# A change to a kernel

A Trainium2 kernel in Tile for eight cores. Each change is traced through the code before it is run; then its result is given, and at the end why.

## The inputs

From the reference program:

~~~python
D_MODEL = 1024
BATCH = 1
SEQ = 1024
DEPTH = 1
SB_HEADS = 8
SB_HEAD_DIM = 64
SB_WIDTH = SB_HEADS * SB_HEAD_DIM
SB_QBLOCK = 128
DN_HEADS = 8
DN_KEY_DIM = 64
DN_VAL_DIM = 128
DN_QK_WIDTH = DN_HEADS * DN_KEY_DIM
DN_V_WIDTH = DN_HEADS * DN_VAL_DIM
DN_CONV_CH = 2 * DN_QK_WIDTH + DN_V_WIDTH
DN_CONV_WIDTH = 4
DN_CHUNK = 64
D_FF = 2816
FFN_CONV_WIDTH = 3
NORM_EPS = 1e-6
L2_EPS = 1e-6
IN_SIZES = (3 * SB_WIDTH, DN_CONV_CH, DN_V_WIDTH, DN_HEADS, DN_HEADS, 2 * D_MODEL)
IN_WIDTH = int(sum(IN_SIZES))
IN_SPLITS = tuple(int(s) for s in np.cumsum(IN_SIZES)[:-1])
kernel_name = "hybrid_stickbreak_gdn_convffn_block"
_drawn_inputs = setup_float32
def setup_float32(seed: int = 0) -> dict:
    key = jax.random.key(0)
    ks = jax.random.split(key, 24)
    f32 = jnp.float32
    nrm = lambda k, shape, fan_in: jax.random.normal(k, shape, f32) * (fan_in ** -0.5)
    gain = lambda k, shape: 1.0 + 0.02 * jax.random.normal(k, shape, f32)
    x = jax.random.normal(ks[0], (BATCH, SEQ, D_MODEL), f32)
    c = jax.random.normal(ks[1], (BATCH, D_MODEL), f32)
    w_ada = nrm(ks[2], (DEPTH, D_MODEL, 6 * D_MODEL), D_MODEL)
    b_ada = 0.02 * jax.random.normal(ks[3], (DEPTH, 6 * D_MODEL), f32)
    norm1_w = gain(ks[4], (DEPTH, D_MODEL))
    w_in = nrm(ks[5], (DEPTH, D_MODEL, IN_WIDTH), D_MODEL)
    dn_conv_w = nrm(ks[6], (DEPTH, DN_CONV_WIDTH, DN_CONV_CH), DN_CONV_WIDTH)
    dn_A_log = jnp.log(jax.random.uniform(ks[7], (DEPTH, DN_HEADS), f32, 1.0, 16.0))
    dt = jnp.exp(jax.random.uniform(ks[8], (DEPTH, DN_HEADS), f32, jnp.log(0.001), jnp.log(0.1)))
    dn_dt_bias = dt + jnp.log(-jnp.expm1(-dt))
    dn_norm_w = gain(ks[9], (DEPTH, DN_VAL_DIM))
    w_proj_sb = nrm(ks[10], (DEPTH, SB_WIDTH, D_MODEL), SB_WIDTH)
    w_proj_dn = nrm(ks[11], (DEPTH, DN_V_WIDTH, D_MODEL), DN_V_WIDTH)
    w_out = nrm(ks[12], (DEPTH, D_MODEL, D_MODEL), D_MODEL)
    norm2_w = gain(ks[13], (DEPTH, D_MODEL))
    w_ffn_in = nrm(ks[14], (DEPTH, D_MODEL, 2 * D_FF), D_MODEL)
    ffn_conv_w = nrm(ks[15], (DEPTH, FFN_CONV_WIDTH, 2 * D_FF), FFN_CONV_WIDTH)
    ffn_conv_b = 0.02 * jax.random.normal(ks[16], (DEPTH, 2 * D_FF), f32)
    w_ffn_out = nrm(ks[17], (DEPTH, D_FF, D_MODEL), D_FF)
    final_norm_w = gain(ks[18], (D_MODEL,))
    return {"x": x, "c": c, "w_ada": w_ada, "b_ada": b_ada, "norm1_w": norm1_w, "w_in": w_in,
            "dn_conv_w": dn_conv_w, "dn_A_log": dn_A_log, "dn_dt_bias": dn_dt_bias,
            "dn_norm_w": dn_norm_w, "w_proj_sb": w_proj_sb, "w_proj_dn": w_proj_dn, "w_out": w_out,
            "norm2_w": norm2_w, "w_ffn_in": w_ffn_in, "ffn_conv_w": ffn_conv_w,
            "ffn_conv_b": ffn_conv_b, "w_ffn_out": w_ffn_out, "final_norm_w": final_norm_w}
def setup_float32(seed=0):
    import zlib
    import numpy as np
    out = dict(_drawn_inputs(seed))
    spreads = {}
    factors = {'norm1_w': 4.805,
     'dn_norm_w': 8.0,
     'norm2_w': 12.351,
     'ffn_conv_b': 15.165,
     'final_norm_w': 8.489}
    for name, (base, spread) in spreads.items():
        noise = np.random.default_rng([zlib.crc32(name.encode()), seed]).standard_normal(out[name].shape)
        drawn = base * np.exp(spread * noise) if base else spread * noise
        out[name] = __import__('jax').numpy.asarray(drawn.astype(out[name].dtype))
    for name, factor in factors.items():
        out[name] = (out[name] * factor).astype(out[name].dtype)
    return out
def setup_inputs():
    return {k: jnp.asarray(v).astype(jnp.bfloat16) for k, v in setup_float32(0).items()}
~~~

## The kernel

This version passes the check below.

~~~python
import numpy as np
import concourse.bass as bass
from concourse import mybir
BF = mybir.dt.bfloat16
F32 = mybir.dt.float32
I32 = mybir.dt.int32
ALU = mybir.AluOpType
ACT = mybir.ActivationFunctionType
AX = mybir.AxisListType
RG = [list(range(8))]
ALLAX = ("core_a", "core_b", "hbm")
NEG = -1.0e30
DBG = None
def input_shard_spec():
    return {
        "c": (None, ALLAX),
        "w_ada": (None, ALLAX, None),
        "dn_A_log": (None, ALLAX),
        "dn_dt_bias": (None, ALLAX),
    }
def _consts():
    p = np.arange(128)[:, None]
    f = np.arange(128)[None, :]
    same = (p // 64) == (f // 64)
    c = {}
    c["ident"] = (p == f) * 1.0
    c["sbmask"] = np.where(p < f, 0.0, NEG)
    c["negU"] = np.where(p >= f, -1.0, 0.0)
    c["negones"] = -np.ones((128, 128))
    c["decmask"] = np.where(same & (p <= f), 0.0, NEG)
    b16 = (p // 16) == (f // 16)
    c["nbd16T"] = np.where(b16 & (p < f), -1.0, 0.0)
    c["nbd16"] = np.where(b16 & (p > f), -1.0, 0.0)
    c["nM1"] = np.where(((p // 32) == (f // 32)) & (p // 16 > f // 16), -1.0, 0.0)
    c["nM2"] = np.where(((p // 64) == (f // 64)) & (p // 32 > f // 32), -1.0, 0.0)
    bfc = np.concatenate([c[k] for k in BFC], axis=1)
    fc = {}
    fc["TT"] = np.where(same & (p <= f), 1.0, 0.0)
    fc["BO"] = same * 1.0
    fc["nBO"] = same * -1.0
    fc["CA"] = (p < 64) * np.ones((1, 128))
    fc["CB"] = (p >= 64) * np.ones((1, 128))
    f32c = np.concatenate([fc[k] for k in FC], axis=1)
    return bfc.astype(np.float32), f32c.astype(np.float32)
SLOT = {'AT': 0, 'A1': 1, 'N1': 8, 'N2': 9, 'IAT': 2, 'A2': 3, 'A2T': 4, 'P1T': 5, 'A4': 0, 'A4T': 1, 'P2T': 2, 'A8': 3, 'X0T': 4, 'X0': 5, 'Y1': 0, 'X1T': 1, 'X1': 2, 'Y2': 3}
BFC = ["ident", "sbmask", "negU", "negones", "decmask", "nbd16T", "nbd16", "nM1", "nM2"]
FC = ["TT", "BO", "nBO", "CA", "CB"]
def kernel(tc, ins, outs):
    import ml_dtypes
    nc = tc.nc
    V, S, G, T, SP = nc.vector, nc.scalar, nc.gpsimd, nc.tensor, nc.sync
    pid = nc.partition_id()
    bfc_np, f32c_np = _consts()
    bft = nc.inline_tensor(bfc_np.astype(ml_dtypes.bfloat16), name="bf_consts")
    f32t = nc.inline_tensor(f32c_np, name="f32_consts")
    with tc.sbuf_pool(name="sb", bufs=1) as sb, \
            tc.psum_pool(name="ps", bufs=4) as ps1, \
            tc.psum_pool(name="pq", bufs=2) as ps2:
        cur = [sb]
        def t(name, shape, dt=BF, tag=None, pool=None):
            return (pool or cur[0]).tile(shape, dt, name=name, tag=tag or name)
        def p1(shape=(128, 512), dt=F32):
            return ps1.tile(list(shape), dt, name="p1", tag="p1")
        def p2(shape=(128, 1024), dt=F32):
            return ps2.tile(list(shape), dt, name="p2", tag="p2")
        def tt(eng, out, a, b, op):
            return eng.tensor_tensor(out, a, b, op=op)
        def rsqrt(name, x, n, scale, eps):
            a = t(name + "_a", [128, n], F32)
            y = t(name + "_y", [128, n], F32)
            w = t(name + "_w", [128, n], F32)
            V.tensor_scalar(a[:], x, float(scale), float(eps), op0=ALU.mult, op1=ALU.add)
            V.tensor_scalar(y[:].bitcast(I32), a[:].bitcast(I32), 1, None, op0=ALU.logical_shift_right)
            V.tensor_scalar(y[:].bitcast(I32), y[:].bitcast(I32), -1.0, float(0x5F3759DF), op0=ALU.mult, op1=ALU.add)
            for _ in range(3):
                tt(V, w[:], y[:], y[:], ALU.mult)
                tt(V, w[:], w[:], a[:], ALU.mult)
                V.tensor_scalar(w[:], w[:], -0.5, 1.5, op0=ALU.mult, op1=ALU.add)
                tt(V, y[:], y[:], w[:], ALU.mult)
            return y
        def exchange(out, in_, **pat):
            with tc.collective(replica_groups=RG, shared_outs=[out], sems=1) as cc:
                (recv,) = cc.sems
                inc = cc.remote_dma_broadcast_einops(out, in_, remote_sem=recv, **pat)
                cc.wait_inc(recv, inc, acquire=[out])
        cvec = t("cvec", [128, 1])
        SP.dma_start(out=cvec[:], in_=ins["c"][0, :].unsqueeze(1))
        xall = t("xall", [128, 8, 1024], tag="bigA")
        xr = ins["x"][0].rearrange("(t p) d -> p t d", p=128)
        wada = t("wada", [128, 6144], tag="bigC")
        S.dma_start(out=wada[:, 0:2048], in_=ins["w_ada"][0, :, 0:2048])
        SP.dma_start(out=xall[:, 0:2, :], in_=xr[:, 0:2, :])
        SP.dma_start(out=xall[:, 2:4, :], in_=xr[:, 2:4, :])
        cb = t("cb", [128, len(BFC) * 128])
        S.dma_start(out=cb[:], in_=bft[:])
        C = {k: cb[:, i * 128:(i + 1) * 128] for i, k in enumerate(BFC)}
        SP.dma_start(out=xall[:, 4:6, :], in_=xr[:, 4:6, :])
        SP.dma_start(out=xall[:, 6:8, :], in_=xr[:, 6:8, :])
        rows = t("rows", [128, 128])
        G.memset(rows[:], 0.0)
        G.dma_start(out=rows[0:48, :], in_=ins["b_ada"][0].rearrange("(b p) -> b p", p=128))
        G.dma_start(out=rows[48:56, :], in_=ins["norm1_w"][0].rearrange("(b p) -> b p", p=128))
        G.dma_start(out=rows[56:64, :], in_=ins["norm2_w"][0].rearrange("(b p) -> b p", p=128))
        cw = ins["dn_conv_w"][0]
        SP.dma_start(out=rows[88:92, 0:64], in_=cw[:, bass.ds(pid * 64, 64)])
        SP.dma_start(out=rows[88:92, 64:128], in_=cw[:, bass.ds(pid * 64 + 512, 64)])
        SP.dma_start(out=rows[92:96, :], in_=cw[:, bass.ds(pid * 128 + 1024, 128)])
        fcw = ins["ffn_conv_w"][0]
        fcb = ins["ffn_conv_b"]
        for gu in range(2):
            for m in range(3):
                w = 128 if m < 2 else 96
                off = pid * 352 + (gu * 2816 + m * 128)
                r = gu * 3 + m
                SP.dma_start(out=rows[70 + 3 * r:73 + 3 * r, 0:w], in_=fcw[:, bass.ds(off, w)])
                SP.dma_start(out=rows[64 + r:65 + r, 0:w], in_=fcb[:, bass.ds(off, w)])
        wi = ins["w_in"][0].rearrange("(k p) n -> p k n", p=128)
        wgqk = t("wgqk", [128, 8, 128])
        wgv = t("wgv", [128, 8, 128])
        wsqk = t("wsqk", [128, 8, 128])
        wtok = t("wtok", [128, 8, 464], tag="wmid")
        SP.dma_start(out=wgqk[:, :, 0:64], in_=wi[:, :, bass.ds(pid * 64 + 1536, 64)])
        SP.dma_start(out=wgqk[:, :, 64:128], in_=wi[:, :, bass.ds(pid * 64 + 2048, 64)])
        SP.dma_start(out=wgv[:], in_=wi[:, :, bass.ds(pid * 128 + 2560, 128)])
        SP.dma_start(out=wsqk[:, :, 0:64], in_=wi[:, :, bass.ds(pid * 64, 64)])
        SP.dma_start(out=wsqk[:, :, 64:128], in_=wi[:, :, bass.ds(pid * 64 + 512, 64)])
        SP.dma_start(out=wtok[:, :, 0:128], in_=wi[:, :, bass.ds(pid * 128 + 4624, 128)])
        SP.dma_start(out=wtok[:, :, 128:256], in_=wi[:, :, bass.ds(pid * 128 + 5648, 128)])
        SP.dma_start(out=wtok[:, :, 256:384], in_=wi[:, :, bass.ds(pid * 128 + 3584, 128)])
        SP.dma_start(out=wtok[:, :, 384:448], in_=wi[:, :, bass.ds(pid * 64 + 1024, 64)])
        SP.dma_start(out=wtok[:, :, 448:464], in_=wi[:, :, 4608:4624])
        fc = t("fc", [128, len(FC) * 128], F32)
        G.dma_start(out=fc[:], in_=f32t[:])
        F = {k: fc[:, i * 128:(i + 1) * 128] for i, k in enumerate(FC)}
        SP.dma_start(out=wada[:, 2048:6144], in_=ins["w_ada"][0, :, 2048:6144])
        adt = t("adt", [128, 2])
        SP.dma_start(out=adt[:, 0:1], in_=ins["dn_A_log"][0:1, 0:1].partition_broadcast(128))
        SP.dma_start(out=adt[:, 1:2], in_=ins["dn_dt_bias"][0:1, 0:1].partition_broadcast(128))
        dnw = t("dnw", [128, 128])
        SP.dma_start(out=dnw[:], in_=ins["dn_norm_w"][0, :].partition_broadcast(128))
        fnw = t("fnw", [128, 1024])
        SP.dma_start(out=fnw[:], in_=ins["final_norm_w"][:].partition_broadcast(128))
        xown = t("xown", [128, 1024])
        SP.dma_start(out=xown[:], in_=ins["x"][0][bass.ds(pid * 128, 128), :])
        wpsb = t("wpsb", [128, 4, 1024])
        for i in range(2):
            SP.dma_start(out=wpsb[i * 64:i * 64 + 64], in_=ins["w_proj_sb"][0, i * 256:(i + 1) * 256, :].rearrange("(r p) d -> p r d", p=64))
        wpdn = t("wpdn", [128, 8, 1024])
        SP.dma_start(out=wpdn[:], in_=ins["w_proj_dn"][0].rearrange("(r p) d -> p r d", p=128))
        ident = C["ident"]
        rowsT_ps = p1((128, 128), BF)
        T.transpose(rowsT_ps[:], rows[:], ident)
        rowsT = t("rowsT", [128, 128], F32)
        V.tensor_copy(rowsT[:], rowsT_ps[:])
        bada, n1w, n2w = rowsT[:, 0:48], rowsT[:, 48:56], rowsT[:, 56:64]
        fbias, fconv, dconv = rowsT[:, 64:70], rowsT[:, 70:88], rowsT[:, 88:96]
        cact = t("cact", [128, 1])
        S.activation(cact[:], cvec[:], ACT.Silu)
        mod = t("mod", [128, 48], F32)
        for part, (b0, b1) in enumerate(((0, 16), (16, 48))):
            n = b1 - b0
            mp = p1((128, n))
            for b in range(b0, b1):
                T.matmul(mp[:, b - b0:b - b0 + 1], lhsT=wada[:, b * 128:(b + 1) * 128], rhs=cact[:], start=True, stop=True)
            msend = t(f"msend{part}", [128, n], F32)
            V.tensor_copy(msend[:], mp[:])
            mrecv = t(f"mrecv{part}", [128, 8, n], F32)
            exchange(mrecv[:], msend[:], repeat="R p b -> S p R b")
            V.tensor_reduce(mod[:, b0:b1], mrecv[:].rearrange("p r b -> p b r"), axis=AX.X, op=ALU.add)
            tt(V, mod[:, b0:b1], mod[:, b0:b1], bada[:, b0:b1], ALU.add)
        sc1 = t("sc1", [128, 8], F32)
        V.scalar_tensor_tensor(sc1[:], mod[:, 8:16], 1.0, n1w, op0=ALU.add, op1=ALU.mult)
        sh1 = mod[:, 0:8]
        sc2 = t("sc2", [128, 8], F32)
        V.scalar_tensor_tensor(sc2[:], mod[:, 32:40], 1.0, n2w, op0=ALU.add, op1=ALU.mult)
        sh2 = mod[:, 24:32]
        ssq = t("ssq", [128, 8], F32)
        sq_s = t("sq_s", [128, 1024])
        sq_v = t("sq_v", [128, 1024])
        xn = xall
        hT = t("hT", [128, 8, 1024], tag="bigB")
        for half in range(2):
            for i in range(4):
                tl = half * 4 + i
                if i % 2 == 0:
                    S.activation(sq_s[:], xall[:, tl, :], ACT.Square, accum_out=ssq[:, tl:tl + 1])
                else:
                    V.tensor_tensor_reduce(sq_v[:], xall[:, tl, :], xall[:, tl, :], 1.0, 0.0, ALU.mult, ALU.add, ssq[:, tl:tl + 1])
            rst = rsqrt(f"rst{half}", ssq[:, half * 4:half * 4 + 4], 4, 1.0 / 1024, 1e-6)
            for i in range(4):
                tl = half * 4 + i
                V.tensor_scalar(xn[:, tl, :], xall[:, tl, :], rst[:, i:i + 1], None, op0=ALU.mult)
            for k in range(8):
                tp = p1((128, 512), BF)
                for i in range(4):
                    T.transpose(tp[:, i * 128:(i + 1) * 128], xn[:, half * 4 + i, k * 128:(k + 1) * 128], ident)
                dst = hT[:, k, half * 512:(half + 1) * 512]
                if k % 2 == 0:
                    V.tensor_scalar(dst, tp[:], sc1[:, k:k + 1], sh1[:, k:k + 1], op0=ALU.mult, op1=ALU.add)
                else:
                    S.activation(dst, tp[:], ACT.Identity, bias=sh1[:, k:k + 1], scale=sc1[:, k:k + 1])
        mid_cm = tc.sbuf_pool(name="mid", bufs=1)
        cur[0] = mid_cm.__enter__()
        dnd = t("dnd", [128, 8, 128])
        for j in range(8):
            G.tensor_scalar(dnd[:, j, :], ident, dconv[:, j:j + 1], 1.0, op0=ALU.mult, op1=ALU.mult)
        fnd = t("fnd", [128, 18, 128], pool=sb)
        for j in range(18):
            G.tensor_scalar(fnd[:, j, :], ident, fconv[:, j:j + 1], 1.0, op0=ALU.mult, op1=ALU.mult)
        def projT(dst_fn, w):
            for half in range(2):
                pp = p1()
                for k in range(8):
                    T.matmul(pp[:], lhsT=w[:, k, :], rhs=hT[:, k, half * 512:(half + 1) * 512], start=(k == 0), stop=(k == 7))
                dst_fn(half, pp)
        gcat = []
        for which, w in enumerate((wgqk, wgv)):
            pre = t(f"pre{which}", [128, 1027])
            G.memset(pre[:, 0:3], 0.0)
            def ev(half, pp, pre=pre):
                V.tensor_copy(pre[:, 3 + half * 512:3 + (half + 1) * 512], pp[:])
            projT(ev, w)
            post = t(f"post{which}", [128, 1024])
            for half in range(2):
                pp = p1()
                for tap in range(4):
                    T.matmul(pp[:], lhsT=dnd[:, which * 4 + tap, :], rhs=pre[:, tap + half * 512:tap + half * 512 + 512], start=(tap == 0), stop=(tap == 3))
                S.activation(post[:, half * 512:(half + 1) * 512], pp[:], ACT.Silu)
            gcat.append(post)
        qT = t("qT", [64, 1024])
        kT = t("kT", [64, 1024])
        def evs(half, pp):
            V.tensor_scalar(qT[:, half * 512:(half + 1) * 512], pp[0:64, :], 0.125, None, op0=ALU.mult)
            V.tensor_copy(kT[:, half * 512:(half + 1) * 512], pp[64:128, :])
        projT(evs, wsqk)
        gates = t("gates", [128, 8, 256], tag="wide")
        zsil = t("zsil", [128, 8, 128])
        vsb = t("vsb", [128, 8, 64])
        ba = t("ba", [128, 8, 16], F32)
        for tl in range(8):
            pp = p1((128, 464))
            for k in range(8):
                T.matmul(pp[:], lhsT=hT[:, k, tl * 128:(tl + 1) * 128], rhs=wtok[:, k, :], start=(k == 0), stop=(k == 7))
            S.activation(gates[:, tl, :], pp[:, 0:256], ACT.Tanh, scale=0.5)
            S.activation(zsil[:, tl, :], pp[:, 256:384], ACT.Silu)
            V.tensor_copy(vsb[:, tl, :], pp[:, 384:448])
            V.tensor_copy(ba[:, tl, :], pp[:, 448:464])
        wout = t("wout", [128, 8, 1024], tag="bigA", pool=sb)
        SP.dma_start(out=wout[:], in_=ins["w_out"][0].rearrange("(r p) d -> p r d", p=128))
        wfi = t("wfi", [128, 8, 704], tag="wmid", pool=sb)
        wf = ins["w_ffn_in"][0].rearrange("(k p) n -> p k n", p=128)
        SP.dma_start(out=wfi[:, :, 0:352], in_=wf[:, :, bass.ds(pid * 352, 352)])
        SP.dma_start(out=wfi[:, :, 352:704], in_=wf[:, :, bass.ds(pid * 352 + 2816, 352)])
        wo = ins["w_ffn_out"][0].rearrange("(r c) d -> c r d", c=352)
        wfo = []
        for m in range(3):
            w = 128 if m < 2 else 96
            wt = t(f"wfo{m}", [128, 8, 1024], tag="big" + "ABC"[m], pool=sb)
            SP.dma_start(out=wt[0:w], in_=wo[m * 128:m * 128 + w, :, :])
            wfo.append(wt)
        grecv = t("grecv", [128, 8, 256], pool=sb)
        exchange(grecv[:], gates[:], rearrange="R p S c -> S p R c")
        bsel = t("bsel", [128, 8], F32)
        asel = t("asel", [128, 8], F32)
        V.tensor_copy(bsel[:], ba[:, :, bass.ds(pid, 1)].rearrange("p t o -> p (t o)"))
        V.tensor_copy(asel[:], ba[:, :, bass.ds(pid + 8, 1)].rearrange("p t o -> p (t o)"))
        beta = t("beta", [128, 8], F32)
        S.activation(beta[:], bsel[:], ACT.Tanh, scale=0.5)
        V.tensor_scalar(beta[:], beta[:], 0.5, 0.5, op0=ALU.mult, op1=ALU.add)
        adf = t("adf", [128, 2], F32)
        V.tensor_copy(adf[:], adt[:])
        spa = t("spa", [128, 8], F32)
        S.activation(spa[:], asel[:], ACT.Softplus, bias=adf[:, 1:2])
        SPt = [t(f"sp{j}", [128, 1024 - 128 * j]) for j in range(8)]
        At = [t(f"am{j}", [128, 1024 - 128 * j]) for j in range(8)]
        def units():
            for half in range(2):
                for j in range(4 * half + 4):
                    lo = max(128 * j, 512 * half)
                    hi = 512 * half + 512
                    yield half, j, lo, hi, (128 * j >= 512 * half)
        for half, j, lo, hi, diag in units():
            pp = p1()
            T.matmul(pp[:, 0:hi - lo], lhsT=kT[:, j * 128:(j + 1) * 128], rhs=qT[:, lo:hi], start=True, stop=not diag, skip_group_check=True)
            if diag:
                T.matmul(pp[:, 0:128], lhsT=ident, rhs=C["sbmask"], start=False, stop=True, skip_group_check=True)
            S.activation(SPt[j][:, lo - 128 * j:hi - 128 * j], pp[:, 0:hi - lo], ACT.Softplus)
        eA = t("eA", [128, 1], F32)
        S.activation(eA[:], adf[:, 0:1], ACT.Exp)
        g = t("g", [128, 8], F32)
        V.tensor_scalar(g[:], spa[:], eA[:], -1.0, op0=ALU.mult, op1=ALU.mult)
        gp = p1((128, 32))
        T.matmul(gp[:, 0:8], lhsT=F["TT"], rhs=g[:], start=True, stop=True, skip_group_check=True)
        T.matmul(gp[:, 8:16], lhsT=F["BO"], rhs=g[:], start=True, stop=True, skip_group_check=True)
        T.matmul(gp[:, 16:24], lhsT=F["CA"], rhs=g[:], start=True, stop=True, skip_group_check=True)
        T.matmul(gp[:, 24:32], lhsT=F["CB"], rhs=g[:], start=True, stop=True, skip_group_check=True)
        gc = t("gc", [128, 32], F32)
        V.tensor_copy(gc[:], gp[:])
        tt(V, gc[:, 8:16], gc[:, 8:16], gc[:, 0:8], ALU.subtract)
        eg = t("eg", [128, 32], F32)
        S.activation(eg[:], gc[:], ACT.Exp)
        egc, ekd = eg[:, 0:8], eg[:, 8:16]
        TG = t("TG", [128, 8, 128], F32, tag="TG")
        tt(G, TG[:], F["TT"].unsqueeze(1).to_broadcast([128, 8, 128]), g[:].unsqueeze(2).to_broadcast([128, 8, 128]), ALU.mult)
        decT = t("decT", [128, 8, 128])
        for hf in range(2):
            dp = p1()
            T.matmul(dp[:], lhsT=F["BO"], rhs=TG[:, hf * 4:hf * 4 + 4, :], start=True, stop=False, skip_group_check=True)
            for i in range(4):
                T.matmul(dp[:, i * 128:(i + 1) * 128], lhsT=TG[:, hf * 4 + i, :], rhs=F["nBO"], start=False, stop=False, skip_group_check=True)
            T.matmul(dp[:], lhsT=ident, rhs=C["decmask"].unsqueeze(1).to_broadcast([128, 4, 128]), start=False, stop=True, skip_group_check=True)
            S.activation(decT[:, hf * 4:hf * 4 + 4, :], dp[:].rearrange("p (t i) -> p t i", t=4), ACT.Exp)
        qk = t("qk", [128, 8, 128])
        vv = t("vv", [128, 8, 128])
        for src, dst in ((gcat[0], qk), (gcat[1], vv)):
            for hf in range(2):
                tp = p1((128, 512), BF)
                for i in range(4):
                    tl = hf * 4 + i
                    T.transpose(tp[:, i * 128:(i + 1) * 128], src[:, tl * 128:(tl + 1) * 128], ident)
                V.tensor_copy(dst[:, hf * 4:hf * 4 + 4, :], tp[:].rearrange("p (t c) -> p t c", t=4))
        qk2 = t("qk2", [128, 8, 128])
        tt(V, qk2[:], qk[:], qk[:], ALU.mult)
        ssn = t("ssn", [128, 16], F32)
        V.tensor_reduce(ssn[:], qk2[:].rearrange("p t (h c) -> p (t h) c", h=2), axis=AX.X, op=ALU.add)
        rn = rsqrt("rn", ssn[:], 16, 1.0, 1e-6)
        rnv = rn[:].rearrange("p (t h) -> p t h", h=2)
        def bc(ap, n=64):
            return ap.unsqueeze(2).to_broadcast([128, 8, n])
        qn = t("qn", [128, 8, 64])
        kn = t("kn", [128, 8, 64])
        kb = t("kb", [128, 8, 64])
        kd = t("kd", [128, 8, 64])
        qe = t("qe", [128, 8, 64])
        R = t("R", [128, 8, 192])
        rq8 = t("rq8", [128, 8], F32)
        V.tensor_scalar(rq8[:], rnv[:, :, 0], 0.125, None, op0=ALU.mult)
        negbe = t("negbe", [128, 8], F32)
        V.scalar_tensor_tensor(negbe[:], egc, -1.0, beta[:], op0=ALU.mult, op1=ALU.mult)
        tt(V, kn[:], qk[:, :, 64:128], rnv[:, :, 1:2].to_broadcast([128, 8, 64]), ALU.mult)
        tt(V, qn[:], qk[:, :, 0:64], bc(rq8[:]), ALU.mult)
        tt(V, kb[:], kn[:], bc(beta[:]), ALU.mult)
        tt(G, R[:, :, 0:128], vv[:], bc(beta[:], 128), ALU.mult)
        tt(G, R[:, :, 128:192], kn[:], bc(negbe[:]), ALU.mult)
        tt(G, kd[:], kn[:], bc(ekd), ALU.mult)
        tt(G, qe[:], qn[:], bc(egc), ALU.mult)
        knT = t("knT", [64, 1024], tag="pre0")
        kbT = t("kbT", [64, 1024], tag="pre1")
        qnT = t("qnT", [64, 1024], tag="post0")
        for src, dst in ((kn, knT), (kb, kbT), (qn, qnT)):
            tp = p1((64, 1024), BF)
            for i in range(8):
                T.transpose(tp[:, i * 128:(i + 1) * 128], src[:, i, :], ident)
            V.tensor_copy(dst[:], tp[:])
        aT = t("aT", [128, 8, 128])
        LT = t("LT", [128, 8, 128], tag="post1")
        for hf in range(2):
            for rhs, dst in ((kbT, LT), (qnT, aT)):
                pp = p1()
                for i in range(4):
                    sl = slice((hf * 4 + i) * 128, (hf * 4 + i + 1) * 128)
                    T.matmul(pp[:, i * 128:(i + 1) * 128], lhsT=knT[:, sl], rhs=rhs[:, sl], start=True, stop=True, skip_group_check=True)
                tt(V, dst[:, hf * 4:hf * 4 + 4, :], pp[:].rearrange("p (t i) -> p t i", t=4), decT[:, hf * 4:hf * 4 + 4, :], ALU.mult)
        def m4(k):
            return C[k].unsqueeze(1).to_broadcast([128, 4, 128])
        X2T = t("X2T", [128, 8, 128], tag="qk")
        for hf in range(2):
            ctr = [0]
            def nt(name):
                return t(f"{name}_{hf}", [128, 4, 128], tag=f"inv{SLOT[name]}_{hf}")
            def mm4(lhs, rhs, plus=None):
                pp = p1()
                if plus is not None:
                    T.matmul(pp[:], lhsT=ident, rhs=plus[:], start=True, stop=False, skip_group_check=True)
                for i in range(4):
                    T.matmul(pp[:, i * 128:(i + 1) * 128], lhsT=lhs[:, i, :], rhs=rhs[:, i, :], start=plus is None, stop=True, skip_group_check=True)
                return pp
            def v4(pp):
                return pp[:].rearrange("p (t i) -> p t i", t=4)
            def ev(dst, pp):
                ctr[0] += 1
                if ctr[0] % 2:
                    V.tensor_copy(dst[:], v4(pp))
                else:
                    S.activation(dst[:], v4(pp), ACT.Copy)
                return dst
            def tr4(src):
                pp = p1((128, 512), BF)
                for i in range(4):
                    T.transpose(pp[:, i * 128:(i + 1) * 128], src[:, i, :], ident)
                return pp
            LTh = LT[:, hf * 4:hf * 4 + 4, :]
            AT = nt("AT")
            tt(V, AT[:], LTh, m4("nbd16T"), ALU.mult)
            lp = tr4(LTh)
            A1, N1, N2 = nt("A1"), nt("N1"), nt("N2")
            tt(V, A1[:], v4(lp), m4("nbd16"), ALU.mult)
            tt(V, N1[:], v4(lp), m4("nM1"), ALU.mult)
            tt(V, N2[:], v4(lp), m4("nM2"), ALU.mult)
            IAT = nt("IAT")
            tt(G, IAT[:], AT[:], m4("ident"), ALU.add)
            A2 = ev(nt("A2"), mm4(AT, A1))
            A2T = ev(nt("A2T"), mm4(A1, AT))
            P1T = ev(nt("P1T"), mm4(A2, IAT, plus=IAT))
            A4 = ev(nt("A4"), mm4(A2T, A2))
            A4T = ev(nt("A4T"), mm4(A2, A2T))
            P2T = ev(nt("P2T"), mm4(A4, P1T, plus=P1T))
            A8 = ev(nt("A8"), mm4(A4T, A4))
            X0T = ev(nt("X0T"), mm4(A8, P2T, plus=P2T))
            X0 = ev(nt("X0"), tr4(X0T))
            Y1 = ev(nt("Y1"), mm4(N1, X0T))
            X1T = ev(nt("X1T"), mm4(X0, Y1, plus=X0T))
            X1 = ev(nt("X1"), tr4(X1T))
            Y2 = ev(nt("Y2"), mm4(N2, X1T))
            pp = mm4(X1, Y2, plus=X1T)
            V.tensor_copy(X2T[:, hf * 4:hf * 4 + 4, :], v4(pp))
        uw = t("uw", [128, 8, 192])
        for q in range(4):
            pp = p1((128, 2, 192))
            for i in range(2):
                T.matmul(pp[:, i, :], lhsT=X2T[:, q * 2 + i, :], rhs=R[:, q * 2 + i, :], start=True, stop=True, skip_group_check=True)
            V.tensor_copy(uw[:, q * 2:q * 2 + 2, :], pp[:])
        EI = t("EI", [64, 16, 64], tag="qk2")
        tt(G, EI[:], ident[0:64, 0:64].unsqueeze(1).to_broadcast([64, 16, 64]),
           eg[0:64, 16:32].unsqueeze(2).to_broadcast([64, 16, 64]), ALU.mult)
        MT = t("MT", [64, 16, 64], tag="vv")
        Bc = t("Bc", [64, 16, 128], tag="wide")
        for c in range(2):
            rs = slice(c * 64, c * 64 + 64)
            pp = p1((64, 8, 64))
            for tl in range(8):
                T.matmul(pp[:, tl, :], lhsT=uw[rs, tl, 128:192], rhs=kd[rs, tl, :], start=True, stop=True, skip_group_check=True)
            tt(V, MT[:, c * 8:c * 8 + 8, :], pp[:], EI[:, c * 8:c * 8 + 8, :], ALU.add)
            for hf in range(2):
                pp = p1((64, 4, 128))
                for i in range(4):
                    T.matmul(pp[:, i, :], lhsT=kd[rs, hf * 4 + i, :], rhs=uw[rs, hf * 4 + i, 0:128], start=True, stop=True, skip_group_check=True)
                S.activation(Bc[:, c * 8 + hf * 4:c * 8 + hf * 4 + 4, :], pp[:], ACT.Copy)
        QT = t("QT", [64, 8, 128], tag="decT")
        for hf in range(2):
            pp = p1((64, 512))
            for i in range(4):
                tl = hf * 4 + i
                T.matmul(pp[:, i * 128:(i + 1) * 128], lhsT=qe[:, tl, :], rhs=ident, start=True, stop=False, skip_group_check=True)
                T.matmul(pp[:, i * 128:(i + 1) * 128], lhsT=uw[:, tl, 128:192], rhs=aT[:, tl, :], start=False, stop=True, skip_group_check=True)
            V.tensor_copy(QT[:, hf * 4:hf * 4 + 4, :], pp[:].rearrange("p (t i) -> p t i", t=4))
        St = t("St", [64, 16, 128], tag="TG")
        G.memset(St[:, 0, :], 0.0)
        for n in range(15):
            ix = (n % 2) * 8 + n // 2
            if n == 0:
                V.tensor_copy(St[:, 1, :], Bc[:, 0, :])
            else:
                pp = p1((64, 128))
                T.matmul(pp[:], lhsT=MT[:, ix, :], rhs=St[:, n, :], start=True, stop=True)
                tt(V, St[:, n + 1, :], pp[:], Bc[:, ix, :], ALU.add)
        zeros = t("zeros", [128, 128])
        G.memset(zeros[:], 0.0)
        ob = t("ob", [128, 8, 128], tag="qk2")
        gz = zsil
        tt(G, gz[:], zsil[:], dnw[:].unsqueeze(1).to_broadcast([128, 8, 128]), ALU.mult)
        sso = t("sso", [128, 8], F32)
        osq = t("osq", [128, 4, 128], F32, tag="pre1")
        for hf in range(2):
            op = p1()
            T.matmul(op[:], lhsT=zeros[:], rhs=cb[:, 0:512], start=True, stop=False, skip_group_check=True)
            for i in range(4):
                tl = hf * 4 + i
                T.matmul(op[:, i * 128:(i + 1) * 128], lhsT=aT[:, tl, :], rhs=uw[:, tl, 0:128], start=False, stop=False, skip_group_check=True)
                for c0 in (0, 64):
                    T.matmul(op[c0:c0 + 64, i * 128:(i + 1) * 128], lhsT=QT[:, tl, c0:c0 + 64], rhs=St[:, tl * 2 + c0 // 64, :],
                             start=False, stop=(c0 == 64), skip_group_check=True)
            osb = t(f"osb{hf}", [128, 4, 128], F32, tag=f"post{hf}")
            V.tensor_copy(osb[:], op[:].rearrange("p (t i) -> p t i", t=4))
            tt(V, osq[:], osb[:], osb[:], ALU.mult)
            V.tensor_reduce(sso[:, hf * 4:hf * 4 + 4], osq[:], axis=AX.X, op=ALU.add)
            ro = rsqrt(f"ro{hf}", sso[:, hf * 4:hf * 4 + 4], 4, 1.0 / 128, 1e-6)
            for i in range(4):
                tl = hf * 4 + i
                V.scalar_tensor_tensor(ob[:, tl, :], osb[:, i, :], ro[:, i:i + 1], gz[:, tl, :], op0=ALU.mult, op1=ALU.mult)
        obT = t("obT", [128, 1024], tag="pre0")
        for hf in range(2):
            tp = p1((128, 512), BF)
            for i in range(4):
                T.transpose(tp[:, i * 128:(i + 1) * 128], ob[:, hf * 4 + i, :], ident)
            V.tensor_copy(obT[:, hf * 512:(hf + 1) * 512], tp[:])
        obr = t("obr", [128, 8, 128], pool=sb)
        exchange(obr[:], obT[:].rearrange("p (s t) -> p s t", s=8), rearrange="R p S t -> S p R t")
        for half, j, lo, hi, diag in units():
            pp = p1()
            T.matmul(pp[:, 0:hi - lo], lhsT=kT[:, j * 128:(j + 1) * 128], rhs=qT[:, lo:hi], start=True, stop=False, skip_group_check=True)
            jmax = 4 * half + 4
            T.matmul(pp[:, 0:hi - lo], lhsT=C["negU"], rhs=SPt[j][:, lo - 128 * j:hi - 128 * j], start=False, stop=not diag and j == jmax - 1, skip_group_check=True)
            for j2 in range(j + 1, jmax):
                l2 = max(lo, 128 * j2)
                T.matmul(pp[:, l2 - lo:hi - lo], lhsT=C["negones"], rhs=SPt[j2][:, l2 - 128 * j2:hi - 128 * j2], start=False, stop=not diag and j2 == jmax - 1, skip_group_check=True)
            if diag:
                T.matmul(pp[:, 0:128], lhsT=ident, rhs=C["sbmask"], start=False, stop=True, skip_group_check=True)
            S.activation(At[j][:, lo - 128 * j:hi - 128 * j], pp[:, 0:hi - lo], ACT.Exp)
        oaT = t("oaT", [64, 1024])
        for half in range(2):
            pp = p1((64, 512))
            n = 4 * half + 4
            for j in range(n):
                lo = max(128 * j, 512 * half) - 512 * half
                T.matmul(pp[:, lo:512], lhsT=vsb[:, j, :], rhs=At[j][:, 512 * half + lo - 128 * j:512 * half + 512 - 128 * j], start=(j == 0), stop=(j == n - 1), skip_group_check=True)
            V.tensor_copy(oaT[:, half * 512:(half + 1) * 512], pp[:])
        oar = t("oar", [64, 8, 128], pool=sb)
        exchange(oar[:], oaT[:].rearrange("p (s t) -> p s t", s=8), rearrange="R p S t -> S p R t")
        oar2 = t("oar2", [128, 4, 128], pool=sb)
        V.tensor_copy(oar2[0:64], oar[:, 0:4, :])
        V.tensor_copy(oar2[64:128], oar[:, 4:8, :])
        mid_cm.__exit__(None, None, None)
        post_cm = tc.sbuf_pool(name="post", bufs=1, reuse_waits="tile")
        cur[0] = post_cm.__enter__()
        def bcast_rows(name, col0, scale):
            gm = t(name + "_m", [128, 8, 128])
            V.tensor_scalar(gm[:], mod[:, col0:col0 + 8].unsqueeze(2).to_broadcast([128, 8, 128]), scale, None, op0=ALU.mult)
            out = t(name, [128, 1024])
            for hf in range(2):
                pp = p1()
                for i in range(4):
                    T.matmul(pp[:, i * 128:(i + 1) * 128], lhsT=gm[:, hf * 4 + i, :], rhs=ident, start=True, stop=True, skip_group_check=True)
                S.activation(out[:, hf * 512:(hf + 1) * 512], pp[:], ACT.Copy)
            return out
        G1 = bcast_rows("G1", 16, 0.5)
        G2 = bcast_rows("G2", 40, 1.0)
        mg = t("mg", [128, 1024])
        x1 = t("x1", [128, 1024], F32)
        for hf in range(2):
            cs = slice(hf * 512, (hf + 1) * 512)
            pa = p1()
            for r in range(4):
                T.matmul(pa[:], lhsT=oar2[:, r, :], rhs=wpsb[:, r, cs], start=(r == 0), stop=(r == 3))
            pb = p1()
            for r in range(8):
                T.matmul(pb[:], lhsT=obr[:, r, :], rhs=wpdn[:, r, cs], start=(r == 0), stop=(r == 7))
            ma = t(f"ma{hf}", [128, 4, 128])
            mb = t(f"mb{hf}", [128, 4, 128])
            V.scalar_tensor_tensor(ma[:], grecv[:, hf * 4:hf * 4 + 4, 0:128], 1.0, pa[:].rearrange("p (r c) -> p r c", r=4), op0=ALU.add, op1=ALU.mult)
            V.scalar_tensor_tensor(mb[:], grecv[:, hf * 4:hf * 4 + 4, 128:256], 1.0, pb[:].rearrange("p (r c) -> p r c", r=4), op0=ALU.add, op1=ALU.mult)
            tt(V, mg[:, cs], ma[:].rearrange("p r c -> p (r c)"), mb[:].rearrange("p r c -> p (r c)"), ALU.add)
        mgT = t("mgT", [128, 8, 128])
        for hf in range(2):
            tp = p1((128, 512), BF)
            for i in range(4):
                T.transpose(tp[:, i * 128:(i + 1) * 128], mg[:, (hf * 4 + i) * 128:(hf * 4 + i + 1) * 128], ident)
            V.tensor_copy(mgT[:, hf * 4:hf * 4 + 4, :], tp[:].rearrange("p (k c) -> p k c", k=4))
        ss2 = t("ss2", [128, 2], F32)
        for hf in range(2):
            cs = slice(hf * 512, (hf + 1) * 512)
            pp = p1()
            for k in range(8):
                T.matmul(pp[:], lhsT=mgT[:, k, :], rhs=wout[:, k, cs], start=(k == 0), stop=(k == 7))
            tt(V, x1[:, cs], pp[:], G1[:, cs], ALU.mult)
            tt(V, x1[:, cs], x1[:, cs], xown[:, cs], ALU.add)
            S.activation(sq_s[:, cs], x1[:, cs], ACT.Square, accum_out=ss2[:, hf:hf + 1])
        s2 = t("s2", [128, 1], F32)
        tt(V, s2[:], ss2[:, 0:1], ss2[:, 1:2], ALU.add)
        r2 = rsqrt("r2", s2[:], 1, 1.0 / 1024, 1e-6)
        xn2 = t("xn2", [128, 1024])
        V.tensor_scalar(xn2[:], x1[:], r2[:], None, op0=ALU.mult)
        h2s = t("h2s", [128, 8, 128])
        for hf in range(2):
            tp = p1((128, 512), BF)
            for i in range(4):
                k = hf * 4 + i
                T.transpose(tp[:, i * 128:(i + 1) * 128], xn2[:, k * 128:(k + 1) * 128], ident)
            for i in range(4):
                k = hf * 4 + i
                V.tensor_scalar(h2s[:, k, :], tp[:, i * 128:(i + 1) * 128], sc2[:, k:k + 1], sh2[:, k:k + 1], op0=ALU.mult, op1=ALU.add)
        h2T = t("h2T", [128, 8, 8, 128], tag="h2T")
        exchange(h2T[:], h2s[:], repeat="R p k t -> S p R k t")
        ut = t("ut", [128, 3, 1024])
        sg = t("sg", [128, 3, 1024])
        for m in range(3):
            w = 128 if m < 2 else 96
            for gu in range(2):
                r = gu * 3 + m
                pre = t(f"fp{r}", [128, 1026])
                G.memset(pre[:, 0:2], 0.0)
                for half in range(2):
                    pp = p1()
                    for k in range(8):
                        T.matmul(pp[0:w, :], lhsT=wfi[:, k, gu * 352 + m * 128:gu * 352 + m * 128 + w],
                                 rhs=h2T[:, half * 4:half * 4 + 4, k, :], start=(k == 0), stop=(k == 7))
                    if half == 0:
                        V.tensor_copy(pre[0:w, 2:514], pp[0:w, :])
                    else:
                        S.activation(pre[0:w, 514:1026], pp[0:w, :], ACT.Copy)
                for half in range(2):
                    pp = p1()
                    cs = slice(half * 512, (half + 1) * 512)
                    for tap in range(3):
                        T.matmul(pp[0:w, :], lhsT=fnd[0:w, 3 * r + tap, 0:w], rhs=pre[0:w, tap + half * 512:tap + half * 512 + 512], start=(tap == 0), stop=(tap == 2))
                    if gu == 0:
                        S.activation(sg[0:w, m, cs], pp[0:w, :], ACT.Silu, bias=fbias[0:w, r:r + 1])
                    else:
                        V.scalar_tensor_tensor(ut[0:w, m, cs], pp[0:w, :], fbias[0:w, r:r + 1], sg[0:w, m, cs], op0=ALU.add, op1=ALU.mult)
        ur = t("ur", [128, 8, 3, 128])
        G.memset(ut[96:128, 2, :], 0.0)
        exchange(ur[:], ut[:].rearrange("p m (s t) -> p m s t", s=8), rearrange="R p m S t -> S p R m t")
        y = t("y", [128, 1024], F32)
        ss3 = t("ss3", [128, 2], F32)
        for hf in range(2):
            cs = slice(hf * 512, (hf + 1) * 512)
            pp = p1()
            for r in range(8):
                for m in range(3):
                    w = 128 if m < 2 else 96
                    T.matmul(pp[:], lhsT=ur[0:w, r, m, :], rhs=wfo[m][0:w, r, cs], start=(r == 0 and m == 0), stop=(r == 7 and m == 2))
            tt(V, y[:, cs], pp[:], G2[:, cs], ALU.mult)
            tt(V, y[:, cs], y[:, cs], x1[:, cs], ALU.add)
            S.activation(sq_s[:, cs], y[:, cs], ACT.Square, accum_out=ss3[:, hf:hf + 1])
        s3 = t("s3", [128, 1], F32)
        tt(V, s3[:], ss3[:, 0:1], ss3[:, 1:2], ALU.add)
        r3 = rsqrt("r3", s3[:], 1, 1.0 / 1024, 1e-6)
        yo = t("yo", [128, 1024])
        V.scalar_tensor_tensor(yo[:], y[:], r3[:], fnw[:], op0=ALU.mult, op1=ALU.mult)
        yall = t("yall", [128, 8, 1024], tag="h2T")
        exchange(yall[:], yo[:], repeat="R p d -> S p R d")
        nc.sync.dma_start(out=outs[0][0].rearrange("(r p) d -> p r d", p=128), in_=yall[:])
        if DBG is not None:
            DBG(locals())
        post_cm.__exit__(None, None, None)
~~~

## The check

Each version is built for the chip and then run in the instruction-level simulator with its race detector on. The run must end, and the outputs must be finite and agree with the reference within bounds. A version can fail by a data race, a semaphore race, a deadlock, NaN or inf, wrong values, a read of memory that it has not written, or a refusal by the build. The simulator fills memory that was never written with NaN and refuses most reads of bytes that still belong to an earlier tile. Tile gives a tile its slot at its first write; tiles of one tag take their slots in the order in which the code first writes them, while other ready work may be reordered; a deadlock over slots is found when the kernel is built.

## Change 1, to the kernel above

~~~diff
--- before.py
+++ after.py
@@ -3,6 +3,7 @@
 from concourse import mybir
 BF = mybir.dt.bfloat16
 F32 = mybir.dt.float32
+F32R = mybir.dt.float32r
 I32 = mybir.dt.int32
 ALU = mybir.AluOpType
 ACT = mybir.ActivationFunctionType
@@ -115,7 +116,7 @@
                 SP.dma_start(out=rows[70 + 3 * r:73 + 3 * r, 0:w], in_=fcw[:, bass.ds(off, w)])
                 SP.dma_start(out=rows[64 + r:65 + r, 0:w], in_=fcb[:, bass.ds(off, w)])
         wi = ins["w_in"][0].rearrange("(k p) n -> p k n", p=128)
-        wgqk = t("wgqk", [128, 8, 128])
+        wgqk = t("wgqk", [128, 8, 128], tag="wgqk")
         wgv = t("wgv", [128, 8, 128])
         wsqk = t("wsqk", [128, 8, 128])
         wtok = t("wtok", [128, 8, 464], tag="wmid")
@@ -140,7 +141,7 @@
         SP.dma_start(out=dnw[:], in_=ins["dn_norm_w"][0, :].partition_broadcast(128))
         fnw = t("fnw", [128, 1024])
         SP.dma_start(out=fnw[:], in_=ins["final_norm_w"][:].partition_broadcast(128))
-        xown = t("xown", [128, 1024])
+        xown = t("xown", [128, 1024], tag="xown")
         SP.dma_start(out=xown[:], in_=ins["x"][0][bass.ds(pid * 128, 128), :])
         wpsb = t("wpsb", [128, 4, 1024])
         for i in range(2):
@@ -271,7 +272,10 @@
         V.tensor_copy(adf[:], adt[:])
         spa = t("spa", [128, 8], F32)
         S.activation(spa[:], asel[:], ACT.Softplus, bias=adf[:, 1:2])
-        SPt = [t(f"sp{j}", [128, 1024 - 128 * j]) for j in range(8)]
+        sbc = t("sbc", [128, 2, 128], F32R)
+        V.tensor_copy(sbc[:, 0, :], C["negU"])
+        V.tensor_copy(sbc[:, 1, :], C["negones"])
+        SPt = [t(f"sp{j}", [128, 1024 - 128 * j], F32R) for j in range(8)]
         At = [t(f"am{j}", [128, 1024 - 128 * j]) for j in range(8)]
         def units():
             for half in range(2):
@@ -490,10 +494,10 @@
             pp = p1()
             T.matmul(pp[:, 0:hi - lo], lhsT=kT[:, j * 128:(j + 1) * 128], rhs=qT[:, lo:hi], start=True, stop=False, skip_group_check=True)
             jmax = 4 * half + 4
-            T.matmul(pp[:, 0:hi - lo], lhsT=C["negU"], rhs=SPt[j][:, lo - 128 * j:hi - 128 * j], start=False, stop=not diag and j == jmax - 1, skip_group_check=True)
+            T.matmul(pp[:, 0:hi - lo], lhsT=sbc[:, 0, :], rhs=SPt[j][:, lo - 128 * j:hi - 128 * j], start=False, stop=not diag and j == jmax - 1, skip_group_check=True)
             for j2 in range(j + 1, jmax):
                 l2 = max(lo, 128 * j2)
-                T.matmul(pp[:, l2 - lo:hi - lo], lhsT=C["negones"], rhs=SPt[j2][:, l2 - 128 * j2:hi - 128 * j2], start=False, stop=not diag and j2 == jmax - 1, skip_group_check=True)
+                T.matmul(pp[:, l2 - lo:hi - lo], lhsT=sbc[:, 1, :], rhs=SPt[j2][:, l2 - 128 * j2:hi - 128 * j2], start=False, stop=not diag and j2 == jmax - 1, skip_group_check=True)
             if diag:
                 T.matmul(pp[:, 0:128], lhsT=ident, rhs=C["sbmask"], start=False, stop=True, skip_group_check=True)
             S.activation(At[j][:, lo - 128 * j:hi - 128 * j], pp[:, 0:hi - lo], ACT.Exp)
~~~

### Trace

1. The diff, hunk by hunk.
 - Header: a name `F32R = mybir.dt.float32r`.
 - `wgqk` gains `tag="wgqk"`; `xown` gains `tag="xown"`. No shape changes.
 - A new tile `sbc` [128, 2, 128] F32R in pool `mid`, written by two `V.tensor_copy` from `C["negU"]` and `C["negones"]`. The eight `SPt` tiles (tags `sp0` to `sp7`, pool `mid`) go from BF to F32R.
 - The second stick-breaking loop: `lhsT` becomes `sbc[:, 0, :]` or `sbc[:, 1, :]`, with `rhs` the F32R `SPt` tiles. PSUM tag `p1` is unchanged.

2. The tags. `t` computes `tag=tag or name`, so `tag="wgqk"` and `tag="xown"` are the values those calls already had. No other `t(` call uses either tag. Both edits are without effect on slots.

3. Does `sbc` hold the right bytes before it is read? `cb` is loaded by `S.dma_start(out=cb[:], in_=bft[:])`, and `C["negU"]`, `C["negones"]` are 128-column slices of it. The two copies fill indices 0 and 1 of the middle dimension, all 128 partitions and all 256 elements. The values are 0 and -1, exact in any float format. Reads come much later in the second `units()` loop, and Tile orders a read after its tile's write. This closes on the two `V.tensor_copy` lines.

4. Are all `SPt` columns read also written? Unit half 0, j 0: `lo=0, hi=512`, writing `sp0` columns 0 to 511. Half 0, j 3: `lo=384, hi=512`, writing `sp3` columns 0 to 127. Half 1, j 0: `lo=512, hi=1024`, writing `sp0` columns 512 to 1023. Half 1, j 3: `lo=512`, writing `sp3` columns 128 to 639. Half 1, j 7: `lo=896`, writing `sp7` columns 0 to 127, the whole tile. The second loop uses the same `lo` and `hi`. For half 1, j 0, j2 5: `l2 = max(512, 640) = 640`, reading `sp5` columns 0 to 383, which half 1, j 5 wrote (`lo=640, hi=1024`). Indices count elements, so the wider type does not move them. Coverage holds.

5. Are the new operands legal? ScalarE and VectorE write four-byte elements to SBUF, with tiles padded to 32 bytes, so starts are aligned. Each changed matmul pairs F32R with F32R, so no operand pair mixes widths. The widest moving operand is 512 columns, and the Trainium skill's TensorE page gives 128×512 as the moving limit for all dtypes. Output is one bank, 512 fp32. The accumulation group mixes a bf16 first matmul (`start=True`) with F32R ones and a bf16 mask matmul; all add into fp32 PSUM. The TensorE writes land in issue order, so the one `start=True` stays first. The Trainium skill does not say more about float32r rules for a producer; here the producers write the tiles as F32R directly.

6. Do values suffer? The suffix sum of softplus now uses a finer format than bf16, with exact weights. The exponent only gains precision. No wrong value is found.

7. Space. The growth per partition is 4608 elements of `SPt` (128 × 36) going from 9216 to 18432 bytes, plus 1024 bytes for `sbc`: 10240 bytes. That is large enough for a full sum. All pools have `bufs=1`, each tag takes its largest tile, padded to 32 bytes.

8. Pool `sb`, in bytes:
 - `bigA`, `bigB`, `bigC` at 16384 each (`wfo2` exceeds `wada`'s 12288): 49152.
 - `wpdn` 16384, `wpsb` 8192, `wmid` 11264 (`wfi`): 35840.
 - `wgqk`, `wgv`, `wsqk`: 6144. `fnw`, `xown`, `sq_s`, `sq_v`: 8192.
 - `cb` 2304, `fc` 2560, `rows` 256, `rowsT` 512, `dnw` 256: 5888.
 - `mod` 192, `msend0` and `msend1` 192, `mrecv0` and `mrecv1` 1536: 1920.
 - `cvec`, `adt`, `cact`, `sc1`, `sc2`, `ssq` at 32: 192. Six `rst` tiles: 192.
 - `fnd` 4608, `grecv` 4096, `obr` 2048, `oar` 2048, `oar2` 1024: 13824.
 Total: 121344.

9. Pool `mid`, after the change:
 - `dnd` 2048; `pre0`, `pre1` 2080 each; `post0`, `post1` 2048 each; `qT`, `kT` 2048 each: 14400.
 - `wide` 4096, `zsil` 2048, `vsb` 1024, `ba` 512, five small tiles 160: 7840.
 - `SPt` 18432, `At` 9216, `sbc` 1024: 28672.
 - `eA`, `g`, `gc`, `eg`: 320. `TG` 4096, `decT` 2048, `qk`, `vv`, `qk2` 6144: 12288.
 - `ssn` and the `rn` tiles 256; `qn`, `kn`, `kb`, `kd`, `qe` 5120; `R` 3072; `rq8`, `negbe` 64; `aT` 2048: 10560.
 - Inverse slots: `SLOT` uses 0 to 5, 8 and 9, so 8 slots × 2 halves × 1024: 16384.
 - `uw` 3072, `zeros` 256, `sso` 32, `ro` tiles 192, `oaT` 2048: 5600.
 Total: 14400 + 7840 + 28672 + 320 + 12288 + 10560 + 16384 + 5600 = 96064.

10. The comparison. `sb` stays open while `mid` is open, and tiles such as `fnd`, `grecv`, `obr`, `oar` and `oar2` go into `sb` by `pool=sb` during that time. So both totals stand together: 121344 + 96064 = 217408 bytes. The Trainium skill's SBUF page gives 224 KiB active per partition less 16 KiB of DMA-descriptor scratch, about 208 KiB, or 212992 bytes. The excess is 4416 bytes. The version before the change comes to 207168, which fits with 5824 to spare, consistent with it passing. The growth of 10240 exceeds that spare.

11. Could anything take the excess back? The `SPt` tiles have their own tags, written in the first `units()` loop and read in the second, so they live across the whole delta-rule section. `At` likewise has its own tags. The `post` pool opens only after `mid_cm.__exit__`. It holds about 76 KiB, less than `mid`, so the peak is in `mid`. The retained tags `wgqk` and `xown` are shared with nobody, so they free nothing. No printed line lowers the sum.

12. Weighing. Order, coverage, values and matmul shapes close. The one finding is space: 217408 bytes per partition against about 212992, on every schedule, met when the build places the pools. The remaining doubt is the exact scratch reservation, stated as approximate. The forecast is that the build refuses the kernel for lack of SBUF space.

Verdict before the run: the build refuses it (chance of passing: 14 in 100).

### Result

The version was refused by the build.

~~~text
ValueError: Not enough space for pool "mid" with 93.8125 kb per partition, max_allocated=0 in MemoryType.SB. There was 89.34375 kb per partition left
Pool allocated at kernel.py:233
~~~

## Trying a fix

Step 10 found it: pool "mid" asks 93.8125 kb, step 9's 96064 bytes, against 91488 left (89.34375 kb). The shortage is 4576 bytes; F32R `SPt` set it off. Three dead `mid` tags can carry `am0`, `am1` and `am2`, saving 5376 while keeping `SPt` and `sbc`.

~~~diff
--- before.py
+++ after.py
@@ -277,5 +277,4 @@
         V.tensor_copy(sbc[:, 1, :], C["negones"])
         SPt = [t(f"sp{j}", [128, 1024 - 128 * j], F32R) for j in range(8)]
-        At = [t(f"am{j}", [128, 1024 - 128 * j]) for j in range(8)]
         def units():
             for half in range(2):
@@ -491,4 +490,5 @@
         obr = t("obr", [128, 8, 128], pool=sb)
         exchange(obr[:], obT[:].rearrange("p (s t) -> p s t", s=8), rearrange="R p S t -> S p R t")
+        At = [t(f"am{j}", [128, 1024 - 128 * j], tag=("dnd", "R", "wide")[j] if j < 3 else f"am{j}") for j in range(8)]
         for half, j, lo, hi, diag in units():
             pp = p1()
~~~

Tags `dnd`, `R` and `wide` already hold 2048, 3072 and 4096 bytes, enough for 2048, 1792 and 1536. `mid` falls to 90688, leaving 800 bytes. The last readers of `dnd`, `R` and `Bc` precede the second `units()` loop, so slot waits point backwards and no cycle forms. The remaining risk is the mixed bf16 and F32R accumulation, which the space refusal kept from being tested. Chance of passing: 83 in 100.

The patched version passed the check.

The pass confirms that `mid` now fits and that the mixed bf16 and `F32R` groups meet the bounds in the simulator; the patched version was not run on a chip. The patch cures the shortage and keeps the whole change. `At[0]` to `At[2]` now wait for earlier tiles' readers, which gives up possible overlap. `At[0]` could instead take the dead tag `wgqk` in `sb`; no run tested that. Moving only `At[0]` and `At[1]` would save 3840 bytes, less than the 4576 missing, so the third is needed too.

## Why change 1 failed

The rule comes from the message and the way Tile reserves space: each tag of a pool holds `bufs` times its largest tile, and `mid` must fit in what the open `sb` leaves. Before the change `mid` took 85824 bytes, and the 5664 to spare protected these lines; a growth of 10240 used them up.

On a chip. The build refuses this version, so no program exists and nothing reaches a chip.

The trace in hindsight. The forecast was right: step 9's sum and step 10's comparison decided it.
Step 10 is false in two figures: "The excess is 4416 bytes" should be 4576, and "5824 to spare" should be 5664 (91488 − 85824). Its 212992 came from the Trainium skill's approximate 208 KiB. With step 8's 121344 for `sb`, the message implies 212832; no printed line names the missing 160 bytes. Step 12 repeats "about 212992". Step 7's "All pools have `bufs=1`" holds only for the SBUF pools: `ps` has `bufs=4` and `pq` has `bufs=2`, but both lie in PSUM, so the SBUF sums stand.
The result gives the space left for `mid`, which settles the verdict, but it does not state the exact scratch reservation that step 12 doubted. The refusal left the values of step 6 untested; the patched version, which keeps `F32R` in `SPt` and `sbc`, passed the check with them.

To carry over. When tiles in an SBUF pool grow or are added, as when bf16 widens to a four-byte type, add up every open SBUF pool per tag at `bufs` times the largest tile with 32-byte padding, and compare the growth with the spare bytes, allowing that the 208 KiB limit is approximate.
